# Mask-row construction on GpSimd and its semaphore signalling to the sync engine's key and query row copies

A Trainium2 kernel in raw Bass, reviewed for correctness before it was run.

## The reference

~~~python
import math
import jax, jax.numpy as jnp
from jax import lax
import numpy as np
D_MODEL = 1024
BATCH = 1
SEQ = 512
DEPTH = 2
DEC_BATCH = 1
DEC_SEQ = 32
PAST_LEN = 256
CHUNK = 64
N_A_LAYERS = DEPTH // 2
N_B_LAYERS = DEPTH - N_A_LAYERS
CONV_CH = D_MODEL
CONV_WIDTH = 31
N_HEADS = 16
QK_NOPE = 64
QK_ROPE = 32
V_HEAD = 64
KV_LORA = 256
Q_LORA = 512
ROPE_THETA = 10000.0
QBLOCK = 128
NORM_EPS = 1e-6
ATTN_SCALE = 1.0 / math.sqrt(QK_NOPE + QK_ROPE)
kernel_name = 'yoco_conformer_conv_mla_stream_step'
def rmsnorm(x, g):
    xf = x.astype(jnp.float32)
    y = xf * lax.rsqrt(jnp.mean(xf * xf, axis=-1, keepdims=True) + NORM_EPS)
    return (y * g.astype(jnp.float32)).astype(x.dtype)
def layernorm(x, g, b):
    xf = x.astype(jnp.float32)
    mu = jnp.mean(xf, axis=-1, keepdims=True)
    xc = xf - mu
    y = xc * lax.rsqrt(jnp.mean(xc * xc, axis=-1, keepdims=True) + NORM_EPS)
    return (y * g.astype(jnp.float32) + b.astype(jnp.float32)).astype(x.dtype)
def rope(x, pos):
    half = x.shape[-1] // 2
    inv = ROPE_THETA ** (-jnp.arange(half, dtype=jnp.float32) / half)
    ang = pos.astype(jnp.float32)[:, None] * inv[None, :]
    shape = (1, pos.shape[0]) + (1,) * (x.ndim - 3) + (half,)
    cos = jnp.cos(ang).reshape(shape)
    sin = jnp.sin(ang).reshape(shape)
    xf = x.astype(jnp.float32)
    x1, x2 = xf[..., :half], xf[..., half:]
    return jnp.concatenate([x1 * cos - x2 * sin, x2 * cos + x1 * sin], axis=-1).astype(x.dtype)
def conv_module(u, buf, w_in, w_dw, b_dw, g_ln, b_ln, w_out):
    a, gl, z = jnp.split(u @ w_in, 3, axis=-1)
    v = a * jax.nn.sigmoid(gl)
    vp = jnp.concatenate([buf.astype(v.dtype), v], axis=1)
    y = lax.conv_general_dilated(vp, w_dw[:, None, :].astype(vp.dtype), window_strides=(1,),
                                 padding='VALID', dimension_numbers=('NWC', 'WIO', 'NWC'),
                                 feature_group_count=CONV_CH) + b_dw
    y = jax.nn.silu(layernorm(y, g_ln, b_ln))
    out = (y * jax.nn.silu(z)) @ w_out
    return out, vp[:, vp.shape[1] - (CONV_WIDTH - 1):]
def mla_kv_side(h, pos, g_kv_in, w_kv_a, g_kv_a):
    lat = rmsnorm(h, g_kv_in) @ w_kv_a
    c = rmsnorm(lat[..., :KV_LORA], g_kv_a)
    kr = rope(lat[..., KV_LORA:], pos)
    return c, kr
def latent_attention(q_nope, q_rope, q_pos, c, kr, k_pos, w_uk, w_uv):
    q_lat = jnp.einsum('bthn,chn->bthc', q_nope, w_uk)
    s = (jnp.einsum('bthc,bsc->bhts', q_lat, c).astype(jnp.float32)
         + jnp.einsum('bthr,bsr->bhts', q_rope, kr).astype(jnp.float32)) * ATTN_SCALE
    allowed = (k_pos[None, :] // CHUNK) <= (q_pos[:, None] // CHUNK)
    s = jnp.where(allowed[None, None], s, -jnp.inf)
    p = jax.nn.softmax(s, axis=-1).astype(c.dtype)
    o_lat = jnp.einsum('bhts,bsc->bthc', p, c)
    return jnp.einsum('bthc,chv->bthv', o_lat, w_uv)
def mla_mixer(u, pos, c, kr, k_pos, blocked, w_b_in, g_q_a, w_q_b, w_kv_b, w_b_out):
    B, T, _ = u.shape
    p = u @ w_b_in
    qa, z = p[..., :Q_LORA], p[..., Q_LORA:]
    q = (rmsnorm(qa, g_q_a) @ w_q_b).reshape(B, T, N_HEADS, QK_NOPE + QK_ROPE)
    q_nope = q[..., :QK_NOPE]
    q_rope = rope(q[..., QK_NOPE:], pos)
    w_kvb = w_kv_b.reshape(KV_LORA, N_HEADS, QK_NOPE + V_HEAD)
    w_uk, w_uv = w_kvb[..., :QK_NOPE], w_kvb[..., QK_NOPE:]
    if blocked:
        nb = T // QBLOCK
        split = lambda a: a.reshape((B, nb, QBLOCK) + a.shape[2:]).swapaxes(0, 1)
        def blk(args):
            qn, qr, qp = args
            return latent_attention(qn, qr, qp, c, kr, k_pos, w_uk, w_uv)
        o = lax.map(blk, (split(q_nope), split(q_rope), pos.reshape(nb, QBLOCK)))
        o = o.swapaxes(0, 1).reshape(B, T, N_HEADS, V_HEAD)
    else:
        o = latent_attention(q_nope, q_rope, pos, c, kr, k_pos, w_uk, w_uv)
    o = o.reshape(B, T, N_HEADS * V_HEAD)
    return (o * jax.nn.silu(z)) @ w_b_out
def trunk(x, pos, conv_bufs, past_c, past_kr, blocked,
          g_pre, g_post, w_a_in, w_a_dw, b_a_dw, g_a_ln, b_a_ln, w_a_out,
          g_kv_in, w_kv_a, g_kv_a, w_kv_b, w_b_in, g_q_a, w_q_b, w_b_out):
    h = x
    new_conv = []
    c_new = kr_new = None
    c_all = kr_all = k_pos = None
    for layer in range(DEPTH):
        u = rmsnorm(h, g_pre[layer])
        if layer < N_A_LAYERS:
            i = layer
            out, buf = conv_module(u, conv_bufs[i], w_a_in[i], w_a_dw[i], b_a_dw[i],
                                   g_a_ln[i], b_a_ln[i], w_a_out[i])
            new_conv.append(buf)
        else:
            if layer == N_A_LAYERS:
                c_new, kr_new = mla_kv_side(h, pos, g_kv_in, w_kv_a, g_kv_a)
                if past_c is None:
                    c_all, kr_all, k_pos = c_new, kr_new, pos
                else:
                    c_all = jnp.concatenate([past_c.astype(c_new.dtype), c_new], axis=1)
                    kr_all = jnp.concatenate([past_kr.astype(kr_new.dtype), kr_new], axis=1)
                    k_pos = jnp.arange(past_c.shape[1] + x.shape[1])
            j = layer - N_A_LAYERS
            out = mla_mixer(u, pos, c_all, kr_all, k_pos, blocked,
                            w_b_in[j], g_q_a[j], w_q_b[j], w_kv_b, w_b_out[j])
        h = h + rmsnorm(out, g_post[layer])
    return h, jnp.stack(new_conv, axis=0), c_new, kr_new
def setup_inputs(seed: int = 0) -> dict:
    key = jax.random.key(seed)
    ks = jax.random.split(key, 24)
    f32 = jnp.float32
    nrm = lambda k, shape, fan: jax.random.normal(k, shape, f32) * (fan ** -0.5)
    gain = lambda k, shape: 1.0 + 0.05 * jax.random.normal(k, shape, f32)
    small = lambda k, shape: 0.02 * jax.random.normal(k, shape, f32)
    return {
        'x_prompt': jax.random.normal(ks[0], (BATCH, SEQ, D_MODEL), f32),
        'x_sample': jax.random.normal(ks[1], (DEC_BATCH, DEC_SEQ, D_MODEL), f32),
        'state_conv': jax.random.normal(ks[2], (N_A_LAYERS, DEC_BATCH, CONV_WIDTH - 1, CONV_CH), f32),
        'cache_kv_latent': jax.random.normal(ks[3], (DEC_BATCH, PAST_LEN, KV_LORA), f32),
        'cache_k_rope': jax.random.normal(ks[4], (DEC_BATCH, PAST_LEN, QK_ROPE), f32),
        'g_pre': gain(ks[5], (DEPTH, D_MODEL)),
        'g_post': gain(ks[6], (DEPTH, D_MODEL)),
        'w_a_in': nrm(ks[7], (N_A_LAYERS, D_MODEL, 3 * CONV_CH), D_MODEL),
        'w_a_dw': nrm(ks[8], (N_A_LAYERS, CONV_WIDTH, CONV_CH), CONV_WIDTH),
        'b_a_dw': small(ks[9], (N_A_LAYERS, CONV_CH)),
        'g_a_ln': gain(ks[10], (N_A_LAYERS, CONV_CH)),
        'b_a_ln': small(ks[11], (N_A_LAYERS, CONV_CH)),
        'w_a_out': nrm(ks[12], (N_A_LAYERS, CONV_CH, D_MODEL), CONV_CH),
        'g_kv_in': gain(ks[13], (D_MODEL,)),
        'w_kv_a': nrm(ks[14], (D_MODEL, KV_LORA + QK_ROPE), D_MODEL),
        'g_kv_a': gain(ks[15], (KV_LORA,)),
        'w_kv_b': nrm(ks[16], (KV_LORA, N_HEADS * (QK_NOPE + V_HEAD)), KV_LORA),
        'w_b_in': nrm(ks[17], (N_B_LAYERS, D_MODEL, Q_LORA + N_HEADS * V_HEAD), D_MODEL),
        'g_q_a': gain(ks[18], (N_B_LAYERS, Q_LORA)),
        'w_q_b': nrm(ks[19], (N_B_LAYERS, Q_LORA, N_HEADS * (QK_NOPE + QK_ROPE)), Q_LORA),
        'w_b_out': nrm(ks[20], (N_B_LAYERS, N_HEADS * V_HEAD, D_MODEL), N_HEADS * V_HEAD),
    }
def reference(x_prompt, x_sample, state_conv, cache_kv_latent, cache_k_rope,
              g_pre, g_post, w_a_in, w_a_dw, b_a_dw, g_a_ln, b_a_ln, w_a_out,
              g_kv_in, w_kv_a, g_kv_a, w_kv_b, w_b_in, g_q_a, w_q_b, w_b_out):
    weights = (g_pre, g_post, w_a_in, w_a_dw, b_a_dw, g_a_ln, b_a_ln, w_a_out,
               g_kv_in, w_kv_a, g_kv_a, w_kv_b, w_b_in, g_q_a, w_q_b, w_b_out)
    pos_p = jnp.arange(x_prompt.shape[1])
    zero_bufs = jnp.zeros((N_A_LAYERS, x_prompt.shape[0], CONV_WIDTH - 1, CONV_CH), x_prompt.dtype)
    y_prompt, conv_state_prompt, kv_latent_prompt, k_rope_prompt = trunk(
        x_prompt, pos_p, zero_bufs, None, None, True, *weights)
    past_len = cache_kv_latent.shape[1]
    pos_s = past_len + jnp.arange(x_sample.shape[1])
    y_sample, conv_state_sample, kv_latent_sample, k_rope_sample = trunk(
        x_sample, pos_s, state_conv, cache_kv_latent, cache_k_rope, False, *weights)
    return (y_prompt, y_sample, conv_state_prompt, kv_latent_prompt, k_rope_prompt,
            conv_state_sample, kv_latent_sample, k_rope_sample)
_drawn_inputs = setup_inputs
def setup_inputs(seed=0):
    import zlib
    import numpy as np
    out = dict(_drawn_inputs(seed))
    spreads = {}
    factors = {}
    for name, (base, spread) in spreads.items():
        noise = np.random.default_rng([zlib.crc32(name.encode()), seed]).standard_normal(out[name].shape)
        drawn = base * np.exp(spread * noise) if base else spread * noise
        out[name] = __import__('jax').numpy.asarray(drawn.astype(out[name].dtype))
    for name, factor in factors.items():
        out[name] = (out[name] * factor).astype(out[name].dtype)
    return out
~~~

## The kernel before

This version passed the check below.

Parts that the change does not touch are left out, as marked.

~~~python
from contextlib import ExitStack
import concourse.bass as bass
from concourse import mybir
F32 = mybir.dt.float32
F32R = mybir.dt.float32r
BF16 = mybir.dt.bfloat16
ALU = mybir.AluOpType
ACT = mybir.ActivationFunctionType
AX_X = mybir.AxisListType.X
P = 128
D = 1024
KD = D // P
SEQ, DEC, PAST = 512, 32, 256
T = SEQ + DEC
HB = T // 2
NB = 2
LORA = 256
KL = LORA // P
QL = 512
KQ = QL // P
HEADS, NOPE, ROPE, VH = 16, 64, 32, 64
GH = 4
NG = HEADS // GH
KEYS = T + PAST
SKEYS = KEYS - SEQ
WIDTH = 31
HIST = WIDTH - 1
VCOLS = HIST + SEQ + HIST + DEC
CCOLS = VCOLS - HIST
CHUNK = 64
EPS = 1e-6
SCALE = 1.0 / float(NOPE + ROPE) ** 0.5
NEG = -1e30
MROWS = SEQ // P
QK = NOPE + ROPE + MROWS
STAGES = 5
RING = 16
POOL_TAPS = 7
PADDS = POOL_TAPS - 1
LAST_DVE_TAPS, PE_TAPS = 13, 10
def tap_split(j):
    return (LAST_DVE_TAPS, LAST_DVE_TAPS + PE_TAPS) if j == KD - 1 else (WIDTH - POOL_TAPS, WIDTH - POOL_TAPS)
PRODS = 4
U_IN = 0
U_AO = U_IN + 8 * KD
U_KV = U_AO + 2 * KD
U_Q = U_KV + KD
U_Z = U_Q + KD
U_G = U_Z + 2 * KD
GU = KQ + KL
U_BO = U_G + NG * GU
UNITS = U_BO + 2 * KD
POOL_FINAL = 5
AO_AFTER = (1, 2, 3, 4, 5, 6, 7, 8)
# ... lines 55 to 57 left out
ZTASK = TASKS3.index(("z", 0, 0))
C_AT, Q_AT = 4, 6
N_IN, N_LN, N_O, N_H, N_KV, N_Q, N_F = 0, 2, (4, 6), (5, 7), 8, 9, 10
# ... lines 61 to 63 left out
GTASKS = [group_task(*t) for t in (
    ("rope", 2, 0), ("rope", 2, 1), ("nope", 0, 0), ("k", 0, 0), ("v", 0), ("nope", 0, 1), ("v", 1), ("nope", 1, 0),
    ("nope", 1, 1), ("v", 2), ("k", 0, 1), ("v", 3), ("k", 1, 0), ("v", 4), ("k", 1, 1), ("v", 5), ("v", 6))]
NTASK = len(GTASKS)
QTASKS = max(i for i, t in enumerate(GTASKS) if t[0] in ("rope", "nope")) + 1
KT = 7
NS = 9
NITEM = NG * NS
PROLOGUE = 12
STEPS = NITEM + 2
STEP_TASKS = []
# ... lines 75 to 77 left out
ACT_PT = NITEM - 5
AHEAD = {0: (10,), 1: (11,), 6: (12,), 7: (13,), 9: (14,), 10: (15,), 11: (16, 17), 15: (18,), 16: (19,), 19: (20,), 20: (21,), 21: (22, 23),
         24: (24,), 25: (25,), 28: (26,), 29: (27,), 30: (28,), 31: (29,), 33: (30,), 34: (31,)}
FTASKS = [(m, b) for c in range(2) for b in range(2) for m in range(4 * c, 4 * c + 4)]
# ... lines 82 to 95 left out
V_DW = 32
V_BDW = V_DW + 8 * WIDTH
V_GLN, V_BLN, V_KVIN = V_BDW + 8, V_BDW + 16, V_BDW + 24
V_KVA = V_KVIN + 8
V_QA = V_KVA + 2
NVEC = V_QA + 4
# ... lines 102 to 115 left out
def build(nc, x_t, state_t, ckv_t, ckr_t, w_in, w_ao, w_kv, w_bi, w_qb, w_kb, w_bo, vecs_d, cc_d, ss_d, krs_d,
          y_out, conv_out, c_out, kr_out):
    ctx = ExitStack()
    with ctx:
        def sem(name):
            return ctx.enter_context(nc.semaphore(name))
        def keep(name, shape, dt=F32, side="left"):
            return ctx.enter_context(nc.sbuf_tensor(name, shape, dt, side=side))
        def region(side, *specs):
            st = ExitStack()
            return st, [st.enter_context(nc.sbuf_tensor(n, s, d, side=side)) for n, s, d in specs]
        xT = keep("xT", [P, KD, T])
        zs = keep("zs", [P, KD, T])
        rlow_hi = keep("rlow_hi", [P, 8, 512], F32R)
        rlow_lo = keep("rlow_lo", [P, 8, 512], F32R)
        stage = keep("stage", [P, STAGES, 512])
        cc = keep("cc", [P, T])
        ss = keep("ss", [P, T])
        kr = keep("kr", [P, KEYS])
        vecs = keep("vecs", [P, NVEC])
        ones = keep("ones", [P, P])
        warm = keep("warm", [1, 1])
        mean_b = keep("mean_b", [P, T])
        rstd_b = keep("rstd_b", [P, T])
        var_b = keep("var_b", [P, T])
        negmax = keep("negmax", [P, 2, 2])
        rowmax = keep("rowmax", [P, 2, 2])
        rowsum = keep("rowsum", [P, 2, 2])
        rinv = keep("rinv", [P, 2, 2])
        sq = keep("sq", [P, 4, HB], F32, "right")
        left, (act_hi, act_lo, rtop_hi, rtop_lo) = region(
            "left", ("act_hi", [P, KD, T], F32R), ("act_lo", [P, KD, T], F32R),
            ("rtop_hi", [P, 8, 512], F32R), ("rtop_lo", [P, 8, 512], F32R))
        right, (y, v, sig, a_sb, prod, part, acc, state) = region(
            "right", ("y", [P, KD, T], F32), ("v", [P, 2, VCOLS], F32), ("sig", [P, T], F32),
            ("a_sb", [P, T], F32), ("prod", [P, PRODS, CCOLS], F32), ("part", [P, 2, CCOLS], F32),
            ("acc", [P, 2, CCOLS], F32), ("state", [P, KD, HIST], F32))
        right.close()
        qn_hi = keep("qn_hi", [P, KQ, T], F32R, "right")
        qn_lo = keep("qn_lo", [P, KQ, T], F32R, "right")
        c_hi = keep("c_hi", [P, KL, KEYS], F32R, "right")
        c_lo = keep("c_lo", [P, KL, KEYS], F32R, "right")
        right, (qa, cf, kr_ps) = region("right", ("qa", [P, KQ, T], F32), ("cf", [P, KL, KEYS], F32),
                                        ("kr_ps", [2 * ROPE, HB], F32))
        right.close()
        left.close()
        left, (kT, probs, qT, vt, ident) = region(
            "left", ("kT", [P, 2 * GH, KEYS], F32), ("probs", [P, 2, 2, 512], F32),
            ("qT", [P, 2 * GH, T], F32), ("vt", [P, 2 * KT, GH * VH], F32),
            ("ident", [P, P], F32))
        right, (pT, rope_a, rope_r) = region(
            "right", ("pT", [P, 2, 512], F32), ("rope_a", [P, 2, HB], F32), ("rope_r", [P, 2, T], F32))
        right.close()
        left.close()
        right, (fsq,) = region("right", ("fsq", [P, NB, 6, HB], F32))
        right.close()
        left, (o_hi, o_lo, btop_hi, btop_lo) = region(
            "left", ("o_hi", [P, KD, T], F32R), ("o_lo", [P, KD, T], F32R),
            ("btop_hi", [P, 8, 512], F32R), ("btop_lo", [P, 8, 512], F32R))
        left.close()
        diags = [cc[:, P * i:P * i + P] for i in range(4)] + [kr[:, P * i:P * i + P] for i in range(6)]
        eye = mean_b[:, 0:P]
        ps = ctx.enter_context(nc.psum_tensor("ps", [P, 8, 512], F32))
        x_in = [sem(f"x_in{i}") for i in range(4)]
        vecs_in, tables_in, state_in = sem("vecs_in"), sem("tables_in"), sem("state_in")
        cache_in, c_stored = sem("cache_in"), sem("c_stored")
        stage_in = [sem(f"stage_in{i}") for i in range(STAGES)]
        conv_out_done, rope_moved, krows_in, outs_done = (
            sem("conv_out_done"), sem("rope_moved"), sem("krows_in"), sem("outs_done"))
        hi_done = sem("hi_done")
        xsq_done, uhi_done = sem("xsq_done"), sem("uhi_done")
        sqrt_done = sem("sqrt_done")
        mt_evac, prod_done, ysq_done, gate_done = sem("mt_evac"), sem("prod_done"), sem("ysq_done"), sem("gate_done")
        diag_done = sem("diag_done")
        ln_silu, yz_hi = sem("ln_silu"), sem("yz_hi")
        o_evac, osq_done, hsq_done, xn_hi = sem("o_evac"), sem("osq_done"), sem("hsq_done"), sem("xn_hi")
        p_evac, psq_done, c_hi_done, qn_hi_done = sem("p_evac"), sem("psq_done"), sem("c_hi_done"), sem("qn_hi_done")
        g_evac_act, exp_done, pt_evac_act = sem("g_evac_act"), sem("exp_done"), sem("pt_evac_act")
        oo_hi, f_evac, fsq_done = sem("oo_hi"), sem("f_evac"), sem("fsq_done")
        const_set, dve_self, var_done, rstd_done = sem("const_set"), sem("dve_self"), sem("var_done"), sem("rstd_done")
        scaled = sem("scaled")
        u_full, u_lo = sem("u_full"), sem("u_lo")
        tap_done, y_ready = sem("tap_done"), sem("y_ready")
        ln_norm, yz_full = sem("ln_norm"), sem("yz_full")
        h_done, xn_full, xn_lo_dve = sem("h_done"), sem("xn_full"), sem("xn_lo_dve")
        xsum_done = sem("xsum_done")
        osum_done, hsum_done, qsum_done, fsum_done = sem("osum_done"), sem("hsum_done"), sem("qsum_done"), sem("fsum_done")
        kr_done, c_full, qn_full = sem("kr_done"), sem("c_full"), sem("qn_full")
        g_evac_dve, rope_done, max_done, prob_done, pt_evac_dve, att_done = (
            sem("g_evac_dve"), sem("rope_done"), sem("max_done"), sem("prob_done"), sem("pt_evac_dve"), sem("att_done"))
        oo_lo, y_done = sem("oo_lo"), sem("y_done")
        pool_self, y_done_pool = sem("pool_self"), sem("y_done_pool")
        mask_step, mask_set = sem("mask_step"), sem("mask_set")
        pool_set, lo_done, v_done, padd_done = sem("pool_set"), sem("lo_done"), sem("v_done"), sem("padd_done")
        yz_lo, xn_lo, c_lo_done, qn_lo_done = sem("yz_lo"), sem("xn_lo"), sem("c_lo_done"), sem("qn_lo_done")
        xstat_done, mt_done, ystat_done, ymean_done, o_done, ostat_done, hstat_done = (
            sem("xstat_done"), sem("mt_done"), sem("ystat_done"), sem("ymean_done"), sem("o_done"), sem("ostat_done"), sem("hstat_done"))
        ptap_done = sem("ptap_done")
        p_done, pstat_done, g_done = sem("p_done"), sem("pstat_done"), sem("g_done")
        scores_done, pt_done, pv_done, f_done, fstat_done = (
            sem("scores_done"), sem("pt_done"), sem("pv_done"), sem("f_done"), sem("fstat_done"))
        def blk(b):
            return slice(b * HB, (b + 1) * HB)
        def pair(b0):
            return ps[:, b0:b0 + 2, 0:HB]
        def two(ap):
            return ap.rearrange("p (b t) -> p b t", b=NB)
        def slot(u):
            n = unit_cols(u)
            if u >= U_G:
                m = u - U_G
                if m < NG * GU + KD:
                    return rlow_hi[:, m % 8, 0:n], rlow_lo[:, m % 8, 0:n]
                return btop_hi[:, m % 8, 0:n], btop_lo[:, m % 8, 0:n]
            s = u % RING
            if s < 8:
                return rlow_hi[:, s, 0:n], rlow_lo[:, s, 0:n]
            return rtop_hi[:, s - 8, 0:n], rtop_lo[:, s - 8, 0:n]
        def wait_slot(act, u):
            if u < RING:
                return
            if u < U_KV:
                act.wait_ge(mt_done, 3 * (u // 8 - 1))
            elif u < U_Q:
                act.wait_ge(o_done, 12)
            elif u < U_Z:
                act.wait_ge(o_done, 16)
            elif u < U_Z + KD:
                act.wait_ge(p_done, TASKS3.index(("kv", 2, 1)) + 1)
            elif u < U_G:
                act.wait_ge(p_done, TASKS3.index(("q", 3, 1)) + 1)
            elif u < U_G + 8:
                act.wait_ge(p_done, TASKS3.index(("z", 3, 1)) + 1)
            elif u < U_BO + KD:
                g, i = divmod(u - U_G - 8, GU)
                act.wait_ge(g_done, NTASK * g + (QTASKS if i < KQ else NTASK))
            else:
                act.wait_ge(pv_done, NITEM)
        def unit_src(u):
            n = unit_cols(u)
            for first, src in ((U_BO, w_bo), (U_Q, None), (U_KV, w_kv), (U_AO, w_ao), (U_IN, w_in)):
                if u >= first:
                    break
            if src is not None:
                return src[u - first]
            if u < U_G:
                return w_bi[u - U_Q]
            g, i = divmod(u - U_G, GU)
            return w_qb[g * KQ + i] if i < KQ else w_kb[g * KL + i - KQ]
        def scale_unit(dve, u):
            raw = stage[:, u % STAGES, 0:unit_cols(u)]
            gain = unit_gain(u)
            dve.wait_ge(stage_in[u % STAGES], 16 * (u // STAGES + 1))
            nc.vector.tensor_scalar(raw, raw, vecs[:, gain:gain + 1], None, ALU.mult).then_inc(scaled, 1)
        def hi(act, u):
            act.wait_ge(stage_in[u % STAGES], 16 * (u // STAGES + 1))
            wait_slot(act, u)
            if unit_gain(u) is not None:
                act.wait_ge(scaled, u - U_KV + 1)
            nc.scalar.activation(slot(u)[0], stage[:, u % STAGES, 0:unit_cols(u)], ACT.Copy).then_inc(hi_done, 1)
        def lo(pool, u):
            pool.wait_ge(hi_done, u + 1)
            h, l = slot(u)
            nc.gpsimd.tensor_tensor(l, stage[:, u % STAGES, 0:unit_cols(u)], h.bitcast(F32),
                                    ALU.subtract).then_inc(lo_done, 1)
        def ready(pe, u):
            pe.wait_ge(lo_done, u + 1)
        def mm3(out, w, xh, xl, start, stop):
            wh, wl = w
            nc.tensor.matmul(out, wh, xh, start=start, stop=False)
            nc.tensor.matmul(out, wh, xl, start=False, stop=False)
            return nc.tensor.matmul(out, wl, xh, start=False, stop=stop)
        def cols(w, c, n=P):
            return w[0][:, c:c + n], w[1][:, c:c + n]
        block = ctx.enter_context(nc.Block())
        @block.sync
        def _(sp):
            def load(u):
                if u >= STAGES:
                    sp.wait_ge(lo_done, u - STAGES + 1)
                sp.dma_start(stage[:, u % STAGES, 0:unit_cols(u)], unit_src(u)).then_inc(stage_in[u % STAGES], 16)
            for i in range(4):
                b, k = i // 2, KD // 2 * (i % 2)
                sp.dma_start(xT[:, k:k + KD // 2, blk(b)], x_t[:, k:k + KD // 2, blk(b)]).then_inc(x_in[i], 16)
                if i == 1:
                    for u in range(3):
                        load(u)
            sp.dma_start(vecs[:], vecs_d).then_inc(vecs_in, 16)
            for u in range(3, 8):
                load(u)
            sp.dma_start(state[:], state_t).then_inc(state_in, 16)
            for j in range(KD):
                for u in range(8 * (j + 1), 8 * (j + 2)):
                    load(u)
                sp.wait_ge(v_done, j + 1)
                sp.dma_start(conv_out[:, j, 0:HIST], v[:, j % 2, SEQ:SEQ + HIST]).then_inc(conv_out_done, 16)
                sp.dma_start(conv_out[:, j, HIST:2 * HIST], v[:, j % 2, VCOLS - HIST:VCOLS]).then_inc(conv_out_done, 16)
            for u in range(U_AO + KD, U_KV):
                load(u)
            sp.wait_ge(ptap_done, 1)
            sp.dma_start(cc[:], cc_d).then_inc(tables_in, 16)
            sp.dma_start(ss[:], ss_d).then_inc(tables_in, 16)
            sp.dma_start(kr[ROPE:2 * ROPE, 0:T], krs_d).then_inc(tables_in, 16)
            sp.dma_start(kr[2 * ROPE:3 * ROPE, T:KEYS], ckr_t).then_inc(cache_in, 16)
            for u in range(U_KV, U_KV + 4):
                load(u)
            sp.wait_ge(yz_lo, 2 * KD)
            sp.dma_start(cf[:, :, T:KEYS], ckv_t).then_inc(cache_in, 16)
            for u in range(U_KV + 4, U_G + GU):
                load(u)
            sp.wait_ge(c_full, KL)
            sp.dma_start(c_out, cf[:, :, 0:T]).then_inc(c_stored, 16)
            sp.wait_ge(kr_done, 2)
            sp.dma_start(kr_out, kr[2 * ROPE:3 * ROPE, 0:T]).then_inc(outs_done, 16)
            for u in range(U_G + GU, U_G + 2 * GU):
                load(u)
            sp.wait_ge(p_done, len(TASKS3))
            sp.wait_ge(mask_set, 2)
            for h in range(2 * GH):
                sp.dma_start(kT[2 * ROPE:QK, h, :], kr[2 * ROPE:QK, :]).then_inc(krows_in, 16)
                sp.dma_start(qT[3 * ROPE:QK, h, :], kr[0:MROWS, 0:T]).then_inc(krows_in, 16)
            for g in range(NG):
                sp.wait_ge(rope_done, 2 * (g + 1))
                for i in range(GH):
                    h = GH * (g % 2) + i
                    for half in range(2):
                        sp.dma_start(qT[NOPE + 16 * half:NOPE + 16 * half + 16, h, :],
                                     rope_r[64 * half + 16 * i:64 * half + 16 * i + 16, g % 2, :]).then_inc(rope_moved, 16)
                if g:
                    first = U_G + GU * (g + 1)
                    for u in range(first, first + GU if g + 1 < NG else UNITS):
                        load(u)
            for n in range(2 * KD):
                b, i = divmod(n, KD)
                m = (0, 5, 1, 2, 6, 3, 4, 7)[i]
                if m < POOL_FINAL:
                    sp.wait_ge(y_done, POOL_FINAL * b + m + 1)
                else:
                    sp.wait_ge(y_done_pool, (KD - POOL_FINAL) * b + m - POOL_FINAL + 1)
                sp.dma_start(y_out[:, m, blk(b)], xT[:, m, blk(b)]).then_inc(outs_done, 16)
            sp.wait_ge(outs_done, 16 * (1 + 2 * KD))
            sp.wait_ge(c_stored, 16)
            sp.wait_ge(conv_out_done, 32 * KD)
        @block.scalar
        def _(act):
            def load_table(func):
                nc.scalar.activation(warm[:], ones[0:1, 0:1], func)
            act.wait_ge(const_set, 1)
            load_table(ACT.Sqrt)
            def xsquare(n):
                b, i = divmod(n, KD // 2)
                act.wait_ge(x_in[n // 2], 16)
                nc.scalar.activation(y[:, 2 * i:2 * i + 2, blk(b)], xT[:, 2 * i:2 * i + 2, blk(b)], ACT.Square).then_inc(xsq_done, 1)
            def sqrt_of(n, b=None):
                s = slice(0, T) if b is None else blk(b)
                act.wait_ge(var_done, n + 1)
                nc.scalar.activation(var_b[:, s], var_b[:, s], ACT.Sqrt).then_inc(sqrt_done, 1)
            for n in range(4):
                xsquare(n)
            hi(act, 0)
            hi(act, 1)
            sqrt_of(N_IN, 0)
            xsquare(4)
            xsquare(5)
            hi(act, 2)
            hi(act, 3)
            xsquare(6)
            xsquare(7)
            for n in range(2 * KD):
                b, k = divmod(n, KD)
                act.wait_ge(u_full, n + 1)
                nc.scalar.activation(act_hi[:, k, blk(b)], y[:, k, blk(b)], ACT.Copy).then_inc(uhi_done, 1)
                if n < 4:
                    hi(act, 4 + n)
                if n >= KD:
                    hi(act, n)
                if n == 6:
                    sqrt_of(N_IN + 1, 1)
            def ysquare(j):
                act.wait_ge(y_ready, j + 1)
                if j >= 2:
                    act.wait_ge(ystat_done, j - 1)
                nc.scalar.activation(sq[:, 2 * (j % 2):2 * (j % 2) + 2, :], two(y[:, j, :]), ACT.Square).then_inc(ysq_done, 1)
            def tap_product(j, i):
                w, after = tap_split(j)[1] + i, i + PRODS
                act.wait_ge(v_done, j + 1)
                if i >= PRODS:
                    act.wait_ge(padd_done, PADDS * j + max(1, i - PRODS))
                elif j:
                    act.wait_ge(padd_done, PADDS * (j - 1) + (after if after < POOL_TAPS else max(1, i)))
                nc.scalar.activation(prod[:, i % PRODS, :], v[:, j % 2, w:w + CCOLS], ACT.Copy,
                                     scale=vecs[:, V_DW + WIDTH * j + w:V_DW + WIDTH * j + w + 1]).then_inc(prod_done, 1)
            for j in range(KD):
                nxt = 8 * (j + 1)
                act.wait_ge(mt_done, 3 * j + 1)
                if j >= 1:
                    act.wait_ge(v_done, j)
                nc.scalar.activation(two(sig[:]), pair(2 * ((3 * j) % 2)), ACT.Sigmoid).then_inc(mt_evac, 1)
                def copy_a():
                    act.wait_ge(mt_done, 3 * j + 2)
                    nc.scalar.activation(two(a_sb[:]), pair(2 * ((3 * j + 1) % 2)), ACT.Copy).then_inc(mt_evac, 1)
                if j == 0:
# ... lines 418 to 642 left out
        def _(dve):
# ... lines 644 to 878 left out
            def gevac(n):
# ... lines 880 to 885 left out
                if kind == "rope":
# ... lines 887 to 897 left out
                    dve.wait_ge(rope_done, 2 * g + half + 1)
                    dve.sem_inc(g_evac_dve, 1)
                    return
                if kind == "k":
# ... lines 902 to 971 left out
                dve.wait_ge(oo_hi, n + 1)
                nc.vector.tensor_tensor(o_lo[:, k, blk(b)], zs[:, k, blk(b)], o_hi[:, k, blk(b)].bitcast(F32),
                                        ALU.subtract).then_inc(oo_lo, 1)
            for b, more, count in ((0, 2, 4), (1, 2, 8), (0, 4, 10), (0, 2, 12)):
                fold(fsq[:, b, 0:2, :], fsq[:, b, more:more + 2, :], fsq_done, count, fsum_done, {10: 1, 12: 3}.get(count, 0))
            for b in range(NB):
                dve.wait_ge(fstat_done, b + 1)
                variance(N_F + b, ps[:, 4 + b, 0:HB], D, b)
                inverse(N_F + b, rstd_b, b)
                dve.wait_ge(f_evac, (12, 16)[b])
                for m in range(POOL_FINAL + 1):
                    if m < POOL_FINAL:
                        at = link(nc.vector.tensor_tensor(zs[:, m, blk(b)], zs[:, m, blk(b)], rstd_b[:, blk(b)], ALU.mult))
                    if m:
                        dve.wait_ge(dve_self, before)
                        nc.vector.tensor_tensor(xT[:, m - 1, blk(b)], xT[:, m - 1, blk(b)], zs[:, m - 1, blk(b)],
                                                ALU.add).then_inc(y_done, 1)
                    before = at
                if b == 0:
                    fold(fsq[:, 1, 0:2, :], fsq[:, 1, 4:6, :], fsq_done, 14, fsum_done, 2)
        @block.gpsimd
        def _(pool):
            nc.gpsimd.memset(v[:, :, 0:HIST], 0.0)
            nc.gpsimd.memset(eye, 0.0).then_inc(pool_set, 1)
            pool.wait_ge(pool_set, 1)
            nc.gpsimd.affine_select(out=eye, in_=eye, compare_op=ALU.not_equal, fill=1.0, base=0,
                                    pattern=[[-1, P]], channel_multiplier=1).then_inc(pool_set, 1)
            for u in range(2 * KD):
                lo(pool, u)
            pool.wait_ge(state_in, 16)
            for j in range(KD):
                nxt = 8 * (j + 1)
                last = j == KD - 1
                if 0 < j < KD - 1:
                    for u in range(4):
                        lo(pool, nxt + u)
                if j >= 2:
                    pool.wait_ge(y_ready, j - 1)
                    pool.wait_ge(conv_out_done, 32 * (j - 1))
                nc.gpsimd.tensor_copy(v[:, j % 2, HIST + SEQ:2 * HIST + SEQ], state[:, j, :])
                pool.wait_ge(mt_evac, 3 * j + 2)
                nc.gpsimd.tensor_tensor(v[:, j % 2, HIST:HIST + SEQ], a_sb[:, 0:SEQ], sig[:, 0:SEQ], ALU.mult)
                nc.gpsimd.tensor_tensor(v[:, j % 2, 2 * HIST + SEQ:VCOLS], a_sb[:, SEQ:T], sig[:, SEQ:T],
                                        ALU.mult).then_inc(v_done, 1)
                if j == 1:
                    for i in range(4):
                        lo(pool, nxt + 4 + i)
                elif j > 1 and not last:
                    lo(pool, nxt + 4)
                for i in range(1, WIDTH - tap_split(j)[1]):
                    if i < 4 and 2 <= j < KD - 1:
                        lo(pool, nxt + 4 + i)
                    pool.wait_ge(prod_done, POOL_TAPS * j + i + 1)
                    p = part[:, j % 2, :]
                    if i >= 2:
                        pool.wait_ge(padd_done, PADDS * j + i - 1)
                    nc.gpsimd.tensor_tensor(p, prod[:, i % PRODS, :], prod[:, 0, :] if i == 1 else p,
                                            ALU.add).then_inc(padd_done, 1)
            for u in range(U_AO, U_AO + KD):
                lo(pool, u)
            def rest(full, half, low, n, done, got):
                pool.wait_ge(got, n)
                nc.gpsimd.tensor_tensor(low, full, half.bitcast(F32), ALU.subtract).then_inc(done, 1)
            for n in range(2 * KD):
                b, k = divmod(n, KD)
                rest(y[:, k, blk(b)], act_hi[:, k, blk(b)], act_lo[:, k, blk(b)], n + 1, yz_lo, yz_hi)
                if n + 1 in AO_AFTER:
                    lo(pool, U_AO + KD + AO_AFTER.index(n + 1))
            def xn_rest(n):
                b, m = divmod(n, KD)
                rest(zs[:, m, blk(b)], act_hi[:, m, blk(b)], act_lo[:, m, blk(b)], n + 1, xn_lo, xn_hi)
            for u in range(U_KV, U_KV + 7):
                lo(pool, u)
            for n in range(0, KD, 2):
                xn_rest(n)
            for u in range(U_KV + 7, U_Z):
                lo(pool, u)
            for n in range(KD, 2 * KD, 2):
                xn_rest(n)
            for k in range(KL):
                rest(cf[:, k, T:KEYS], c_hi[:, k, T:KEYS], c_lo[:, k, T:KEYS], k + 1, c_lo_done, c_hi_done)
            def mask_rows(rows, cols, value, first):
                area = kr[rows:rows + MROWS, 0:cols]
                steps = 3 * (rows != 0)
                nc.gpsimd.memset(area, value).then_inc(mask_step, 1)
                pool.wait_ge(mask_step, steps + 1)
                nc.gpsimd.affine_select(out=area, in_=area, compare_op=ALU.is_ge, fill=0.0, base=-first,
                                        pattern=[[1, cols]], channel_multiplier=-P).then_inc(mask_step, 1)
                pool.wait_ge(mask_step, steps + 2)
                nc.gpsimd.affine_select(out=area, in_=area, compare_op=ALU.is_ge, fill=0.0, base=first + CHUNK - 1,
                                        pattern=[[-1, cols]], channel_multiplier=P).then_inc(mask_step, 1)
                pool.wait_ge(mask_step, steps + 3)
            pool.wait_ge(ptap_done, 1)
            mask_rows(0, T, 1.0, 0)
            mask_rows(3 * ROPE, KEYS, NEG, CHUNK)
            pool.sem_inc(mask_set, 2)
            for u in range(U_Z, U_Z + KD):
                lo(pool, u)
            for i in range(2 * KD):
                if i < KD // 2:
                    lo(pool, U_Z + KD + 2 * i)
                    lo(pool, U_Z + KD + 2 * i + 1)
                if i >= KD:
                    lo(pool, U_G + i - KD)
                if C_AT <= i < C_AT + KL:
                    k = i - C_AT
                    rest(cf[:, k, 0:T], c_hi[:, k, 0:T], c_lo[:, k, 0:T], KL + k + 1, c_lo_done, c_hi_done)
                if Q_AT <= i < Q_AT + KQ:
                    k = i - Q_AT
                    rest(qa[:, k, :], qn_hi[:, k, :], qn_lo[:, k, :], k + 1, qn_lo_done, qn_hi_done)
            pool.wait_ge(p_done, len(TASKS3))
            nc.gpsimd.memset(ident[:], 0.0).then_inc(pool_set, 1)
            pool.wait_ge(pool_set, 3)
            nc.gpsimd.affine_select(out=ident[:], in_=ident[:], compare_op=ALU.not_equal, fill=1.0, base=0,
                                    pattern=[[-1, P]], channel_multiplier=1).then_inc(pool_set, 1)
            for u in range(U_G + KD, UNITS):
                lo(pool, u)
            for b in range(NB):
                pool.wait_ge(rstd_done, N_F + b + 1)
                pool.wait_ge(f_evac, (12, 16)[b])
                for m in range(POOL_FINAL, KD):
                    nc.gpsimd.tensor_tensor(zs[:, m, blk(b)], zs[:, m, blk(b)], rstd_b[:, blk(b)],
                                            ALU.mult).then_inc(pool_self, 1)
                    if m > POOL_FINAL:
                        pool.wait_ge(pool_self, (KD - POOL_FINAL) * b + m - POOL_FINAL)
                        nc.gpsimd.tensor_tensor(xT[:, m - 1, blk(b)], xT[:, m - 1, blk(b)], zs[:, m - 1, blk(b)],
                                                ALU.add).then_inc(y_done_pool, 1)
                pool.wait_ge(pool_self, (KD - POOL_FINAL) * (b + 1))
                nc.gpsimd.tensor_tensor(xT[:, KD - 1, blk(b)], xT[:, KD - 1, blk(b)], zs[:, KD - 1, blk(b)],
                                        ALU.add).then_inc(y_done_pool, 1)
        @block.tensor
        def _(pe):
            def sums(bank, src, k, done=None):
                ins = nc.tensor.matmul(ps[:, bank, 0:HB], ones[:], src, start=k == 0, stop=k == KD - 1)
                if done is not None:
                    ins.then_inc(done, 1)
            pe.wait_ge(const_set, 1)
            def xstat(b):
                pe.wait_ge(xsum_done, 4 * (b + 1))
                nc.tensor.matmul(ps[:, 4 + b, 0:HB], ones[:], y[:, 0, blk(b)], start=True, stop=True).then_inc(xstat_done, 1)
            xstat(0)
            def ystats(j):
                last = j == KD - 1
                pe.wait_ge(y_ready, j + 1)
                for b in range(NB):
                    sums(4 + b, y[:, j, blk(b)], j, ymean_done if last else None)
                for b in range(NB):
                    pe.wait_ge(ysq_done, j + 1 + (b if last else 0))
                    sums(6 + b, sq[:, 2 * (j % 2) + b, :], j, ystat_done if b or last else None)
            for j in range(KD):
                if j == 0:
                    for b in range(NB):
                        for k in range(KD):
                            if b == 0:
                                ready(pe, k)
                                if k == 4:
                                    xstat(1)
                            pe.wait_ge(u_lo, KD * b + k + 1)
                            for t in range(2):
                                last = mm3(ps[:, 2 * t + b, 0:HB], cols(slot(k), P * t), act_hi[:, k, blk(b)],
                                           act_lo[:, k, blk(b)], k == 0, k == KD - 1)
                                if b and k == KD - 1:
                                    last.then_inc(mt_done, 1)
                for i in range(2 if j == 0 else 0, 3):
                    t = 3 * j + i
                    if t >= 2:
                        pe.wait_ge(mt_evac, t - 1)
                    for k in range(KD):
                        if i == 0:
                            ready(pe, 8 * j + k)
                        w = cols(slot(8 * j + k), P * i)
                        for b in range(NB):
                            last = mm3(ps[:, 2 * (t % 2) + b, 0:HB], w, act_hi[:, k, blk(b)], act_lo[:, k, blk(b)],
                                       k == 0, k == KD - 1)
                    last.then_inc(mt_done, 1)
                if j >= 2:
                    ystats(j - 2)
            pe.wait_ge(mt_evac, 3 * KD - 1)
            pe.wait_ge(v_done, KD)
            pe.wait_ge(diag_done, PE_TAPS)
# ... lines 1152 to 1160 left out
            def product(bank, units, m, b, kts, stats=None, fresh=None):
                for k in kts:
                    if m == 0 and b == 0:
                        ready(pe, units + k)
                    if fresh is not None:
                        fresh(k)
                    last = mm3(ps[:, bank, 0:HB], cols(slot(units + k), P * m), act_hi[:, k, blk(b)],
                               act_lo[:, k, blk(b)], k == 0, k == KD - 1)
                    if stats is not None and k == KD // 2 - 1:
# ... lines 1170 to 1205 left out
            for p, (kind, m, b) in enumerate(TASKS3):
# ... lines 1207 to 1211 left out
                if kind == "kv" and m == KL:
                    for k in range(KD):
                        last = mm3(ps[0:2 * ROPE, p % 4, 0:HB], cols(slot(U_KV + k), LORA, 2 * ROPE),
                                   act_hi[:, k, blk(b)], act_lo[:, k, blk(b)], k == 0, k == KD - 1)
                    last.then_inc(p_done, 1)
# ... lines 1217 to 1226 left out
            def gtask(n):
# ... lines 1228 to 1243 left out
                if kind in ("rope", "nope"):
                    for k in range(KQ):
                        last = mm3(ps[:, bank, 0:HB], cols(slot(base + k), P * m), qn_hi[:, k, blk(half)],
                                   qn_lo[:, k, blk(half)], k == 0, k == KQ - 1)
                elif kind == "k":
                    keys = slice(400 * half, 400 * half + 400)
                    for k in range(KL):
                        last = mm3(ps[:, bank, 0:400], cols(slot(base + KQ + k), P * m), c_hi[:, k, keys],
                                   c_lo[:, k, keys], k == 0, k == KL - 1)
                else:
                    rows = min(P, KEYS - P * m)
                    keys = slice(P * m, P * m + rows)
                    for k in range(KL):
                        wh, wl = cols(slot(base + KQ + k), GH * NOPE, GH * VH)
                        out = ps[0:rows, bank, 0:GH * VH]
                        nc.tensor.matmul(out, c_hi[:, k, keys], wh, start=k == 0, stop=False)
# ... lines 1260 to 1353 left out
            def fproduct(n, kts):
                m, b = FTASKS[n]
                for k in kts:
                    last = mm3(ps[:, n % 4, 0:HB], cols(slot(U_BO + 8 * (m // 4) + k), P * (m % 4)), o_hi[:, k, blk(b)],
                               o_lo[:, k, blk(b)], k == 0, k == KD - 1)
                return last
# ... lines 1360 to 1376 left out
def kernel(x_prompt, x_sample, state_conv, cache_kv_latent, cache_k_rope,
# ... lines 1378 to 1413 left out
    cc = np.tile(cos, (8, 1))
    ss = np.concatenate([np.tile(sin, (4, 1)), -np.tile(sin, (4, 1))], axis=0)
# ... lines 1416 to 1425 left out
    args = [nc.dram_tensor(k, a.shape, mb.dt.from_np(a.dtype), kind="ExternalInput").ap() for k, a in arrays.items()]
    args += [nc.dram_tensor(k, s, mb.dt.float32, kind="ExternalOutput").ap() for k, s in outs.items()]
# ... lines 1428 to 1436 left out
~~~

## The change

The kernel folds the chunk mask into the score matmul by building extra rows in `kr` on GpSimd and copying them by DMA into `kT` and `qT` for every head slot. Each of the two row groups takes a memset and two `affine_select` passes, every one waiting for the previous. The change lets one semaphore, `mask_set`, count all six steps for both the GpSimd chain and the sync engine. This removes `mask_step` and the separate `pool.sem_inc(mask_set, 2)`, and the sync engine now waits for six.

~~~diff
--- before.py
+++ after.py
@@ -204,9 +204,9 @@
         g_evac_dve, rope_done, max_done, prob_done, pt_evac_dve, att_done = (
             sem("g_evac_dve"), sem("rope_done"), sem("max_done"), sem("prob_done"), sem("pt_evac_dve"), sem("att_done"))
         oo_lo, y_done = sem("oo_lo"), sem("y_done")
         pool_self, y_done_pool = sem("pool_self"), sem("y_done_pool")
-        mask_step, mask_set = sem("mask_step"), sem("mask_set")
+        mask_set = sem("mask_set")
         pool_set, lo_done, v_done, padd_done = sem("pool_set"), sem("lo_done"), sem("v_done"), sem("padd_done")
         yz_lo, xn_lo, c_lo_done, qn_lo_done = sem("yz_lo"), sem("xn_lo"), sem("c_lo_done"), sem("qn_lo_done")
         xstat_done, mt_done, ystat_done, ymean_done, o_done, ostat_done, hstat_done = (
             sem("xstat_done"), sem("mt_done"), sem("ystat_done"), sem("ymean_done"), sem("o_done"), sem("ostat_done"), sem("hstat_done"))
@@ -329,9 +329,9 @@
             sp.dma_start(kr_out, kr[2 * ROPE:3 * ROPE, 0:T]).then_inc(outs_done, 16)
             for u in range(U_G + GU, U_G + 2 * GU):
                 load(u)
             sp.wait_ge(p_done, len(TASKS3))
-            sp.wait_ge(mask_set, 2)
+            sp.wait_ge(mask_set, 6)
             for h in range(2 * GH):
                 sp.dma_start(kT[2 * ROPE:QK, h, :], kr[2 * ROPE:QK, :]).then_inc(krows_in, 16)
                 sp.dma_start(qT[3 * ROPE:QK, h, :], kr[0:MROWS, 0:T]).then_inc(krows_in, 16)
             for g in range(NG):
@@ -1052,20 +1052,19 @@
                 rest(cf[:, k, T:KEYS], c_hi[:, k, T:KEYS], c_lo[:, k, T:KEYS], k + 1, c_lo_done, c_hi_done)
             def mask_rows(rows, cols, value, first):
                 area = kr[rows:rows + MROWS, 0:cols]
                 steps = 3 * (rows != 0)
-                nc.gpsimd.memset(area, value).then_inc(mask_step, 1)
-                pool.wait_ge(mask_step, steps + 1)
+                nc.gpsimd.memset(area, value).then_inc(mask_set, 1)
+                pool.wait_ge(mask_set, steps + 1)
                 nc.gpsimd.affine_select(out=area, in_=area, compare_op=ALU.is_ge, fill=0.0, base=-first,
-                                        pattern=[[1, cols]], channel_multiplier=-P).then_inc(mask_step, 1)
-                pool.wait_ge(mask_step, steps + 2)
+                                        pattern=[[1, cols]], channel_multiplier=-P).then_inc(mask_set, 1)
+                pool.wait_ge(mask_set, steps + 2)
                 nc.gpsimd.affine_select(out=area, in_=area, compare_op=ALU.is_ge, fill=0.0, base=first + CHUNK - 1,
-                                        pattern=[[-1, cols]], channel_multiplier=P).then_inc(mask_step, 1)
-                pool.wait_ge(mask_step, steps + 3)
+                                        pattern=[[-1, cols]], channel_multiplier=P).then_inc(mask_set, 1)
+                pool.wait_ge(mask_set, steps + 3)
             pool.wait_ge(ptap_done, 1)
             mask_rows(0, T, 1.0, 0)
             mask_rows(3 * ROPE, KEYS, NEG, CHUNK)
-            pool.sem_inc(mask_set, 2)
             for u in range(U_Z, U_Z + KD):
                 lo(pool, u)
             for i in range(2 * KD):
                 if i < KD // 2:
~~~

## The check

The check is the build for the chip, then a run in the instruction-level simulator with its race detector on. The run must end, and the outputs must be finite and agree with the reference within bounds. The ways it can end:

A. it passes
B. a data race: two accesses to the same memory (SBUF, PSUM or DRAM) that nothing orders, a PSUM bank conflict among them
C. a semaphore race: a wait that different increments can meet, or an increment or clear that is not ordered with a wait and can change what the wait sees
D. deadlock or hang: instructions wait on each other for ever, whether the build finds the cycle, the simulator stops, or the run times out
E. NaN or inf turns up in an output or on the way
F. wrong values: finite, but they differ from the reference by more than the check allows
G. a read of memory that was never written or still holds another tile's data, or an access out of bounds
H. the build refuses the kernel: no space, an operand or instruction that the hardware rules do not allow, or a check of the builder such as low-precision accumulation
I. the chip stops the program with an error

## The review, before the run

**Counts.** `mask_rows` runs twice, and each run has three instructions with `.then_inc(mask_set, 1)`.
- For `rows == 0`, `steps = 3 * (rows != 0)` is 0 and the waits are 1, 2 and 3.
- For `rows == 3 * ROPE` (96), `steps` is 3 and the waits are 4, 5 and 6.
- The total is 6, and `sp.wait_ge(mask_set, 6)` needs exactly 6. No loop surrounds these calls, so nothing accumulates further.
- The removed `pool.sem_inc(mask_set, 2)` would have brought the total to 8. It is gone, so no stray increment can satisfy the wait early.

**Which increment meets each wait.** All six increments come from GpSimd. Instruction n+1 is issued only after GpSimd has waited for n, so the value n can come only from instruction n. The sync engine's wait for 6 is met only by the second `affine_select` of the second call. One semaphore watched by two engines at different thresholds is no hazard here, because its six increments come in one fixed order and it is never cleared.

**Data ordering into the DMAs.** The copies read `kr[2 * ROPE:QK, :]` (partitions 64–99) and `kr[0:MROWS, 0:T]` (partitions 0–3).
- The sixth increment is attached to the producing instruction, so it fires when that instruction completes. The Trainium skill's page "PSUM — Partial Sum Buffer" gives this as the sound form of a completion signal.
- The first group is finished before step 4 starts, because GpSimd waits for 3. The chain therefore carries every write of both groups to the sync engine.
- The old sequencer increment followed the same wait for 6, so it carried no additional mask write.

**Same-engine hazards on GpSimd.** Each `affine_select` works in place on what the previous step wrote. The waits for 1, 2, 4 and 5 still stand between them. The two groups use disjoint partitions, 0–3 and 96–99.

**Earlier contents of `kr`.** The diagonals occupy columns 0–767 of `kr`. `pool.wait_ge(ptap_done, 1)` still precedes the first memset. The table load into `kr[ROPE:2 * ROPE, 0:T]` and the cache load into `kr[2 * ROPE:3 * ROPE, T:KEYS]` touch partitions 32–63 and 64–95, disjoint from the mask rows.

**Ordering lost with the old increment.** The old increment also came after GpSimd's earlier waits, such as `c_hi_done` in `rest`. The six mask instructions follow those waits in program order too, so the sync engine inherits the same history. `kT` and `qT` reuse bytes of the activation and weight region. The sync engine still waits for `p_done` at `len(TASKS3)`, after the matmuls have consumed GpSimd's low parts.

**Deadlock.** The mask steps depend on `ptap_done` and earlier GpSimd work, as before. The sync engine's wait stays at the same program point. The loads it issues before that wait are unchanged, so GpSimd's later `lo` calls gain no new dependency.

**Build, shapes and numerics.** Operands, partition starts (0 and 96), fill values and patterns are identical. One semaphore fewer is allocated. No arithmetic changes, and no read of unwritten memory is introduced.

**Least trusted place.** Code left out of the listing could hold another `wait_ge(mask_set, 2)`, which would now pass after the first `affine_select`. A leftover `mask_step` would fail at build. The visible design makes either unlikely: the mask rows reach matmul only through the DMA copies, which have their own `krows_in`. The only visible consumer of `mask_set` outside GpSimd is the sync engine, and its threshold was updated. The visible `pool_set` chain likewise counts in-place GpSimd steps directly.

Chances: A 95%, B 2%, C 1%, D 0.5%, E 0.2%, F 0.3%, G 0.3%, H 0.5%, I 0.2%.

Forecast: A.

## The result

The version passed the check. It also gave the right result on a Trainium2 chip.

## An earlier try

An earlier version of this change failed with a data race:

~~~text
RaceCondition: Serialization hazard (Pool instruction with Q7 core 0 reading SBUF partitions 96-111 then Pool instruction with Q7 core 6 reading SBUF partitions 96-111): the earlier instruction is Pool instruction #209 and engine Pool is only synchronized with Pool instructions through #208 when the current instruction issues; two Q7 cores both reading, or both writing, the same 16 SBUF partitions at the same time can corrupt data and hang the Pool engine (seen on trn2 hardware). Make the Pool engine wait for the earlier instruction's completion before it issues the current one.
Earlier instruction:
I-4022 :  PL TensorScalarAffineSelect wait:S[mask_set]>=5 out=[dt.float32@kr_set+76800:[[800, 4], [1, 800]]] in=[R[Pool_zero], dt.float32@kr_set+76800:[[800, 4], [1, 800]]] base=127 pattern=[[-1, 800]] channel_multiplier=128 compare_op=AluOpType.is_ge fill_value=nan  update:S[mask_set]++1
Current instruction:
I-4024 :  PL TensorTensor wait:S[hi_done]>=97 out=[dt.float32r@rlow_lo_set:[[4096, 128], [1, 512]]] in=[dt.float32@stage_set+512:[[2560, 128], [1, 512]], dt.float32@rlow_hi_set:[[4096, 128], [1, 512]]] op=AluOpType.subtract  update:S[lo_done]++1
~~~

From that version to this one:

~~~diff
--- before.py
+++ after.py
@@ -1054,18 +1054,19 @@
                 area = kr[rows:rows + MROWS, 0:cols]
                 steps = 3 * (rows != 0)
                 nc.gpsimd.memset(area, value).then_inc(mask_set, 1)
                 pool.wait_ge(mask_set, steps + 1)
                 nc.gpsimd.affine_select(out=area, in_=area, compare_op=ALU.is_ge, fill=0.0, base=-first,
                                         pattern=[[1, cols]], channel_multiplier=-P).then_inc(mask_set, 1)
                 pool.wait_ge(mask_set, steps + 2)
                 nc.gpsimd.affine_select(out=area, in_=area, compare_op=ALU.is_ge, fill=0.0, base=first + CHUNK - 1,
                                         pattern=[[-1, cols]], channel_multiplier=P).then_inc(mask_set, 1)
+                pool.wait_ge(mask_set, steps + 3)
             pool.wait_ge(ptap_done, 1)
             mask_rows(0, T, 1.0, 0)
             mask_rows(3 * ROPE, KEYS, NEG, CHUNK)
             for u in range(U_Z, U_Z + KD):
                 lo(pool, u)
             for i in range(2 * KD):
                 if i < KD // 2:
                     lo(pool, U_Z + KD + 2 * i)
                     lo(pool, U_Z + KD + 2 * i + 1)
~~~

## Which parts matter

Each of these was run through the same check:

- the change without its part at lines 208 to 208 (from `mask_step, mask_set = sem("mask_step"), sem("mask_set")`) of the kernel before: passed the check
- the change without its part at lines 333 to 333 (from `sp.wait_ge(mask_set, 2)`) of the kernel before: passed the check

## Why

**The last wait inside `mask_rows`.** The earlier try decides this. It lacked only `pool.wait_ge(mask_set, steps + 3)`, and it failed with a data race.

The message can be placed by counting.
- The earlier instruction has `base=127`, which is `first + CHUNK - 1` with `first` 64. Its output starts at `kr_set+76800`, row 96 of 800 columns. It is the second `affine_select` of the second call, step 6.
- The current instruction waits for `hi_done` 97. Since `U_Z` is 96, it is `lo(pool, U_Z)`, the first work after the mask.

These two share no written data. The message says that Q7 core 0 reads partitions 96-111 for the four-row operation, while core 6 reads the same partitions for the 128-row subtract. Two cores reading one group of 16 partitions at once is the hazard. GpSimd was known to be synchronized only through #208, because step 6 had waited only for 5.

The version here has the wait for 6 before `lo(pool, U_Z)`, and it passes. The old kernel had the same wait as `pool.wait_ge(mask_step, steps + 3)`.

**The chain of in-place steps.** Each `affine_select` reads what the previous step wrote. The waits are 1, 2, 3 in the first call and 4, 5, 6 in the second, against six increments, all from GpSimd. Without the offset `steps`, the second call's waits would already be met when it starts, and they would no longer order its in-place steps (not run).

**The hand-over to the DMA copies.** `sp.wait_ge(mask_set, 6)` is correct, but its threshold of 6 is not what carries the result. The run with that part left out, so with `sp.wait_ge(mask_set, 2)` against six increments, also passed.

The likely reason is in `load(u)`, which waits `sp.wait_ge(lo_done, u - STAGES + 1)`.
- The last load before the mask wait is unit `U_G + 2 * GU - 1`, which is 123. It needs `lo_done` at 119.
- GpSimd issues exactly 96 `lo` calls before the mask steps: 16, then 48 for `j` 1 to 6, then 8 and 8 for `U_AO`, then 7 and 9 up to `U_Z`.
- Any count above 96 therefore comes after GpSimd's own wait for 6.

The sync engine has thus already inherited the end of the mask before it reaches `mask_set`. Removing its wait altogether was not run. A threshold above 6 would leave the sync engine waiting for ever (not run).

**The declaration.** The run that kept `mask_step` allocated but unused passed, so freeing that semaphore plays no part in correctness.

**Earlier contents of `kr`.** `pool.wait_ge(ptap_done, 1)` still stands before the first memset, after the diagonals' use. The mask rows are partitions 0–3 and 96–99; the visible table and cache loads into `kr` go to 32–95.

**Not settled.** The earlier try dropped the wait for 3 as well as the wait for 6. Its message names only the pair of step 6 and the subtract that follows it, so whether the wait for 3 is needed by itself is open. A tool that reports one pair also does not show whether others lay behind it.

## On a chip

This version also gave the right result on a Trainium2 chip, so little is left open for it beyond repeated runs with other timing. The tool message says that overlapping reads by two Q7 cores can corrupt data and hang the Pool engine, as seen on trn2 hardware; whether the earlier try would have done so on a chip is not shown.

## The review in hindsight

The forecast was right. The step that decided it was the count: six increments, waits for 1 to 6 on GpSimd, with "Instruction n+1 is issued only after GpSimd has waited for n".

The review did not see why the last of those waits matters. Under same-engine hazards it says "The waits for 1, 2, 4 and 5 still stand between them" and looks only at the mask operations themselves. It did not ask there what follows step 6 on GpSimd. That is `lo(pool, U_Z)`, over all 128 partitions, and the missing wait there is exactly what failed the earlier try. The read-against-read rule itself appears only in the tool message, so the review could have marked the spot but not proved the rule.

It also rested the hand-over on the threshold of the sync engine, which was sound but is not the only ordering. The run with 2 in place of 6 passed, and the `lo_done` waits in `load` show another ordering in visible code.

One remark suggests a risk that was not there: had `pool.sem_inc(mask_set, 2)` stayed, it would have come after GpSimd's own wait for 6, so it could not have satisfied the sync engine early (not run).

## What to carry to other kernels

When semaphores on GpSimd are merged or trimmed, check each Pool instruction against every later one issued before a wait for its completion, even where the two share no data. In the earlier try the race detector asked for a completion wait between a four-row operation starting at partition 96 and a full-height one, because different Q7 cores read the same 16 partitions. The Trainium skill's "GPSIMD Engine Reference" says likewise that consecutive Pool instructions are not a barrier between the cores. When a wait's threshold changes, look for other waits that already imply it, since a pass may rest on those.
